# A change to a kernel

A Trainium2 kernel in raw Bass. Each change is traced through the code before it is run; then its result is given, and at the end why.

## The inputs

From the reference program:

~~~python
D_MODEL = 1024
BATCH = 1
SEQ = 128
DEPTH = 1
DEC_BATCH = 1
DEC_SEQ = 512
PAST_LEN = 128
GRID_W = 64
RMS_EPS = 1e-6
S5_WIDTH = D_MODEL // 2
S5_GROUP = 16
S5_GROUPS = S5_WIDTH // S5_GROUP
S5_STATE = 64
HG_HEADS = 4
HG_DK = 128
HG_DV = (D_MODEL // 2) // HG_HEADS
HG_WIDTH = HG_HEADS * HG_DV
HG_KW = HG_HEADS * HG_DK
HG_CHUNK = 64
N_EXPERTS = 16
N_GROUPS = 4
EXPERTS_PER_GROUP = N_EXPERTS // N_GROUPS
TOP_K = 2
D_FF = D_MODEL
MOE_BLOCK = 128
IN_COLS = S5_WIDTH + 3 * HG_KW + 2 * HG_WIDTH + 2 * D_MODEL
IN_SPLITS = (S5_WIDTH, S5_WIDTH + HG_KW, S5_WIDTH + 2 * HG_KW, S5_WIDTH + 3 * HG_KW,
             S5_WIDTH + 3 * HG_KW + HG_WIDTH, S5_WIDTH + 3 * HG_KW + 2 * HG_WIDTH,
             S5_WIDTH + 3 * HG_KW + 2 * HG_WIDTH + D_MODEL)
kernel_name = 'hybrid_s5_hgrn2_moe_diffusion_step'
~~~

The reference program's inputs, by name, type and shape:

~~~text
x_prompt: float32 [1, 128, 1024]
x_sample: float32 [1, 512, 1024]
state_s5_re: float32 [1, 1, 2, 32, 64]
state_s5_im: float32 [1, 1, 2, 32, 64]
state_hg: float32 [1, 1, 2, 4, 128, 128]
c: float32 [1, 1024]
c_ctx: float32 [1024]
w_ada: float32 [1, 1024, 6144]
b_ada: float32 [1, 6144]
norm1_w: float32 [1, 1024]
norm2_w: float32 [1, 1024]
w_in: float32 [1, 1024, 5120]
s5_lam_re: float32 [1, 2, 32, 64]
s5_lam_im: float32 [1, 2, 32, 64]
s5_log_step: float32 [1, 2, 32]
s5_b_re: float32 [1, 32, 64, 16]
s5_b_im: float32 [1, 32, 64, 16]
s5_c_re: float32 [1, 32, 16, 64]
s5_c_im: float32 [1, 32, 16, 64]
s5_d: float32 [1, 32, 16]
s5_w_glu: float32 [1, 512, 512]
s5_b_glu: float32 [1, 512]
hg_lb_logits: float32 [1, 2, 512]
hg_norm_w: float32 [1, 512]
w_br_s5: float32 [1, 512, 1024]
w_br_hg: float32 [1, 512, 1024]
w_out: float32 [1, 1024, 1024]
router_w: float32 [1024, 16]
router_b: float32 [16]
moe_w_gate: float32 [1, 16, 1024, 1024]
moe_w_up: float32 [1, 16, 1024, 1024]
moe_w_down: float32 [1, 16, 1024, 1024]
norm_f_w: float32 [1024]
~~~

## The kernel

This version passes the check below. Parts that the changes do not touch are left out, as marked.

~~~python
import itertools
import numpy as np
import concourse.bass as bass
from concourse import mybir
from contextlib import ExitStack
F32 = mybir.dt.float32
I32 = mybir.dt.int32
U8 = mybir.dt.uint8
ALU = mybir.AluOpType
ACT = mybir.ActivationFunctionType
AX = mybir.AxisListType
P = 128
D = 1024
KD = D // P
SAMPLE = 512
# ... lines 16 to 18 left out
CH = TOK // P
SCH = SAMPLE // P
EPS = 1e-6
BLK = 8
NB = TOK // BLK
# ... lines 24 to 31 left out
HEADS = 4
LEVELS = 7
SMALL_LEVELS = 5
TILE = 32
EXPERTS, EGROUPS, EPG = 16, 4, 4
MB = 64
OVER = (2 * TOK - EXPERTS) // MB
NBLK = EXPERTS + OVER
X_ROWS = (NBLK + 2) * MB
Y_ROWS = NBLK * MB
DFF = 1024
KF = DFF // P
STAGED = 4
# ... lines 45 to 61 left out
SMALL_COLS = _at
# ... lines 63 to 65 left out
def hybrid_step(nc, x_t, x_rows, pos_rows, small, const, masks, stream, w_out, norm_f, hg_state, router_w,
                w_gate, w_up, w_down, y_rows, s5_new, hg_new):
    ctx = ExitStack()
    with ctx:
        def sem(name):
            return ctx.enter_context(nc.semaphore(name))
        base = nc.sbuf_base
        base = (base + 63) // 64 * 64
        def at(name, offset, shape, dt=F32):
            return nc.alloc_sbuf_tensor_at(name, shape, dt, offset=base + offset)
        top = [0]
# ... lines 77 to 83 left out
        sm = put("small_params", [P, SMALL_COLS])
# ... lines 85 to 105 left out
        ring0 = top[0]
        ring = put("weight_ring", [P, RING, KD, P])
        qs0 = top[0]
# ... lines 109 to 123 left out
        end = top[0]
        top[0] = end + 2048
# ... lines 126 to 157 left out
        gates = at("gates", qs0 + 20480, [P, 2, 2, 2, HALF])
        mtmp = at("merge_tmp", qs0 + 30720, [P, 2, HALF])
        diag = at("row_diag", qs0 + 33280, [P, 2, 512])
        a2_row = at("scale2_row", pool0, [P, 2, D])
        b2_row = at("shift2_row", pool0 + 8192, [P, 2, D])
        wo = at("w_out_sb", pool0 + 30720, [P, KD, D])
        xp = at("x_and_pos", pool0 + 63488, [P, 2, 2, D])
        x2 = at("x2", small_end, [P, CH, D])
# ... lines 166 to 178 stand in the diff
        ada_rows2 = [ada_rows, ada_rows_b]
        rt = at("router_tiles", gone, [P, 24, CH * EXPERTS])
        rcmp = at("router_compare", gone + 24 * 320, [P, 2, CH * EXPERTS * EPG])
        rint = at("router_ints", gone + 24 * 320 + 2560, [P, 80], I32)
        rw_scaled = at("router_w_scaled", end + 4096, [P, 2, KD, 32])
        rw_shift = at("router_w_shift", end + 6144, [P, KD, 2, EXPERTS])
        rbias = at("router_bias", end + 7168, [P, 2, EXPERTS])
        raw = at("router_raw", end + 7296, [P, CH, EXPERTS])
        part = at("router_parts", end + 7616, [P, 2, P])
        assert end + 7616 + 1024 <= top[0]
# ... lines 189 to 195 stand in the diff
        y_blk = at("y_block", qs0 + 8192, [P, 512])
        silu = at("silu_tmp", qs0 + 10240, [P, 2, MB])
# ... lines 198 to 207 stand in the diff
        def pair(job):
            n = job % 3
            return ps[:, 2 * n:2 * n + 2, 0:HALF]
        def pair_flat(job):
            n = job % 3
            return ps[:, 2 * n:2 * n + 2, :]
        def bank(job):
            return ps[:, 6 + job % 2, :]
        u_dram = nc.dram_tensor("u_scratch", [4, P, BLK, NB], F32, kind="Internal").ap()
        g_dram = nc.dram_tensor("g_scratch", [GROUPS, GC, BLK, NB], F32, kind="Internal").ap()
        x_sorted = nc.dram_tensor("x_sorted", [X_ROWS, D], F32, kind="Internal").ap()
# ... lines 219 to 231 left out
        h2_ready = sem("h2_ready")
        x_scattered = sem("x_scattered")
        gu_in = [sem(f"gu_in{s}") for s in range(KF)]
        dn_in = [sem(f"dn_in{s}") for s in range(KF)]
        stage_in = [sem(f"stage_in{s}") for s in range(STAGED)]
# ... lines 237 to 242 left out
        down_done = sem("down_done")
# ... lines 244 to 251 left out
        zeroed = sem("zeroed")
# ... lines 253 to 265 left out
        x_blk_in = sem("x_blk_in")
        y_copied = sem("y_copied")
        xt_done = sem("xt_done")
        y_stored = sem("y_stored")
        y_zeroed = sem("y_zeroed")
# ... lines 271 to 276 stand in the diff
        y_last_ready = sem("y_last_ready")
        summed = sem("summed")
        c_ready = sem("c_ready")
# ... lines 280 to 292 left out
        for_dve = sem("for_dve")
        dve_took = sem("dve_took")
# ... lines 295 to 298 left out
        xt_copied = sem("xt_copied")
        silu_ready = sem("silu_ready")
# ... lines 301 to 315 left out
        prod_ready = sem("prod_ready")
        n = 0
        A = {}
        for name, count in (("ada1a", 2), ("ss1", 1), ("ada1b", 2), ("u", 4), ("v", 5), ("gt", 8), ("x", 8), ("ff", 4), ("fb_a", 2),
                            ("mid", 34), ("head", 9), ("gate", 12), ("h2t", 10)):
            A[name] = n
            n += count
# ... lines 323 to 329 stand in the diff
            a, m = SMALL[name]
            return sm[:, a:a + m]
# ... lines 332 to 334 left out
        def bc(ap, axis, m):
            shape = list(ap.shape)
            return ap.unsqueeze(axis).broadcast_to(tuple(shape[:axis] + [m] + shape[axis:]))
        ident, ones = con("ident"), con("ones")
# ... lines 339 to 342 left out
        IN_MERGE = 12
        Y_ZERO = (EXPERTS - 2) * MB
        ZEROED = 16 * ((X_ROWS + P - 1) // P + (Y_ROWS - Y_ZERO + P - 1) // P - 2)
# ... lines 346 to 356 left out
        HEAD_JOBS = "G0 S0 S1 G1 S2 S3 G2 S4 G3".split()
        def gate_job(n):
            return A["head"] + HEAD_JOBS.index(f"G{n}") if n < 4 else A["gate"] + n - 4
        def squares_job(c):
# ... lines 361 to 371 stand in the diff
            return V["att"] + ATT_JOBS.index(name)
        TILE_CHUNKS = ((0, 3), (3, CH))
# ... lines 374 to 378 left out
        def _(sp):
            sp.dma_start(sm[:, :], small).then_inc(small_in, 16)
# ... lines 381 to 394 left out
            sp.dma_start(wo[:, :, :], w_out).then_inc(wo_in, 16)
# ... lines 396 to 401 left out
            def first_expert(slots):
                for n in slots:
# ... lines 404 to 429 stand in the diff
                for s in range(staged):
                    sp.wait_ge(slot_filled, n * STAGED + (s + 1 - STAGED))
                    sp.dma_start(stage[s], (w_gate, w_up)[s % 2][bass.ds(e, 1), s // 2, :, :, :]
                                 .rearrange("a p k c -> p (a k c)")).then_inc(stage_in[s], 16)
                sp.wait_ge(gu_done, b * KF + (staged // 2 + 1))
                sp.sem_inc(gate_free, 1)
                for f in range(staged // 2, KF):
                    if f > staged // 2:
                        sp.wait_ge(gu_done, b * KF + (f + 1))
# ... lines 439 to 442 left out
                for f in range(KF):
                    sp.wait_ge(down_done, b * KF + (f + 1))
# ... lines 445 to 467 left out
        def _(pool):
            steps = [0]
            def done(ins):
                steps[0] += 1
                ins.then_inc(pool_step, 1)
                pool.wait_ge(pool_step, steps[0])
# ... lines 474 to 484 left out
            for r in range(0, X_ROWS, P):
                n = min(P, X_ROWS - r)
                pool.dma_start(x_sorted[r:r + n, :].rearrange("r (h d) -> r h d", h=2), bc(zero[0:n, :], 1, 2))\
                    .then_inc(zeroed, 16)
            for r in range(Y_ZERO, Y_ROWS, P):
                n = min(P, Y_ROWS - r)
                pool.dma_start(y_sorted[r:r + n, :].rearrange("r (h d) -> r h d", h=2), bc(zero[0:n, :], 1, 2))\
                    .then_inc(zeroed if r < Y_ROWS - 2 * P else y_zeroed, 16)
            pool.wait_ge(zeroed, ZEROED)
            pool.wait_ge(y_zeroed, 32)
# ... lines 495 to 507 left out
            pool.wait_ge(for_dve, att_job("N31") + 1)
# ... lines 509 to 516 left out
            pool.wait_ge(zeroed, ZEROED)
            pool.wait_ge(dest_ready, 1)
            pool.wait_ge(h2_ready, CH)
            for c in range(CH):
                for j in range(2):
                    pool.indirect_dma_start(out=x_sorted, out_offset=bass.IndirectOffsetOnAxis(ap=dest(c, j), axis=0),
                                            in_=h2[:, c, :], in_offset=None).then_inc(x_scattered, 16)
            pool.wait_ge(route_ready, 1)
            pool.sem_inc(y_copied, 1)
# ... lines 526 to 528 left out
            with pool.Fori(1, EXPERTS - 1) as n:
                b = pool.value_load(rint[0:1, bass.ds(n + START, 1)], min_val=0, max_val=NBLK)
                for s in range(STAGED):
# ... lines 532 to 534 left out
                    if s % 2 == 0:
                        pool.wait_ge(gu_done, b * KF + (f + 1))
# ... lines 537 to 540 left out
            pool.wait_ge(y_stored, stored * 32 + 32)
# ... lines 542 to 551 left out
        def _(act):
# ... lines 553 to 557 left out
            nc.scalar.activation(lt[:, 2, :], par("log_step"), ACT.Exp).then_inc(step_ready, 1)
            act.wait_ge(lb_sub, 1)
            nc.scalar.activation(lb[:, :], lb[:, :], ACT.Exp).then_inc(lb_exp, 1)
            def take(job, out, func, src=None, **kw):
                act.wait_ge(for_act, job + 1)
                nc.scalar.activation(out, pair(job) if src is None else src, func, **kw).then_inc(act_took, 1)
# ... lines 564 to 575 left out
            nc.scalar.activation(rms[:, :, :], pair(A["ss1"]), ACT.Ln, scale=1.0 / D, bias=eps).then_inc(rms_log, 1)
# ... lines 577 to 605 left out
            for n in range(8):
# ... lines 607 to 609 left out
                src = pair(job).rearrange("p a (i b) -> p a i b", b=NB)
# ... lines 611 to 614 left out
                nc.scalar.activation(xh[:, SB + 1:NB + 1, c0:c0 + 8].rearrange("p s (a i) -> p a i s", a=2), two,
                                     ACT.Copy).then_inc(act_took, 1)
# ... lines 617 to 631 left out
            def take_ada(i):
                if i >= 2:
                    act.wait_ge(for_dve, att_job(f"S{i - 2}") + 1)
# ... lines 635 to 638 left out
            def join(level, pieces):
                half = 1 << level
                for p in pieces:
                    src, to = ((kd[0], k_both), (kd[1], k_both), (qd[0], q_both), (qd[1], q_both))[p]
                    side = (0, 1, 1, 0)[p]
                    act.wait_ge(piece_ready[p], level + 1)
                    if level >= 2 and p == 0:
                        act.wait_ge(for_dve, att_job(f"N{level - 2}1") + 1)
                    nc.scalar.activation(sides(to[level % 2], half)[side], sides(src, half)[side], ACT.Copy)\
                        .then_inc(both_ready, 1)
            def take_keys(d):
                for n in range(4):
                    job = mid_job("FR"[d], n)
                    if d == 1 and n == 0:
                        act.wait_ge(for_dve, att_job("KF3") + 1)
# ... lines 654 to 693 left out
            def square_o(c):
                act.wait_ge(for_dve, V["o"] + c + 1)
                nc.scalar.activation(o_sq[:, c % 2, :, :], bank(V["o"] + c).rearrange("p (h t) -> p h t", h=HEADS),
                                     ACT.Square).then_inc(osq_ready, 1)
            def rstd_o(*chunks):
                for c in chunks:
                    if c >= 2:
                        act.wait_ge(dve_took, V["o"] + c - 1)
# ... lines 702 to 723 left out
            for n in range(4, 2 * KD):
                act.wait_ge(dve_took, br_job(n - 4, 1) + 1)
# ... lines 726 to 739 left out
            def take_logit(c):
                job = h2_job("L", c)
                if c >= 2:
                    act.wait_ge(for_dve, wo_job(f"S{c - 2}") + 1)
# ... lines 744 to 761 left out
            nc.scalar.activation(rt[:, 0, :], raw[:, :, :].rearrange("p c e -> p (c e)"), ACT.Sigmoid).then_inc(logit_in, 1)
            act.wait_ge(route_ready, 1)
            last2 = act.value_load(rint[0:1, LAST2:LAST2 + 1], min_val=EXPERTS - 2, max_val=NBLK - 2)
# ... lines 765 to 778 stand in the diff
                    nc.scalar.activation(silu[:, f % 2, :], ps[:, f % 2, 0:MB], ACT.Silu).then_inc(silu_ready, 1)
            take_gates(lambda f: f, range(1))
            with act.Fori(0, NBLK) as i:
                with act.If(i < last2):
                    take_gates(lambda f: i * KF + f, range(1, KF))
                    act.wait_ge(xt_done, i + 2)
                    copy_x()
                    act.dma_start(x_blk[0:MB, :], x_sorted[bass.ds(i * MB + 2 * MB, MB), :]).then_inc(x_blk_in, 16)
                    take_gates(lambda f: i * KF + (KF + f), range(1))
                    act.wait_ge(y_copied, i + 2)
                    for half in range(2):
                        act.dma_start(y_sorted[bass.ds(i * MB, MB), 512 * half:512 * half + 512],
                                      y_blk[MB * half:MB * half + MB, :]).then_inc(y_stored, 16)
                act.nop()
            for u in range(2):
                take_gates(lambda f: last2 * KF + (u * KF + f), range(1, KF))
                act.wait_ge(xt_done, last2 + (u + 2))
                copy_x()
# ... lines 797 to 803 stand in the diff
                nc.scalar.activation(fsq[:, :], fin[c][:, :], ACT.Square, accum_out=rms2[:, 16 + c:17 + c])\
                    .then_inc(fss_sum, 1)
                act.wait_ge(fss_sum, c + 1)
                nc.scalar.activation(rms2[:, 24 + c:25 + c], rms2[:, 16 + c:17 + c], ACT.Sqrt, scale=1.0 / D, bias=eps)\
                    .then_inc(fss_ready, 1)
        @block.vector
        def _(dve):
            steps = [0]
            vec = nc.vector
            def note(ins):
                steps[0] += 1
                ins.then_inc(dve_step, 1)
            def settle():
                dve.wait_ge(dve_step, steps[0])
            def done(ins):
                note(ins)
                settle()
            def took(ins, job):
                ins.then_inc(dve_took, 1)
                dve.wait_ge(dve_took, job + 1)
            def pos_add():
                xs = x_tt[:, :, 0:SAMPLE].rearrange("p k (r c) -> p k r c", c=64)
                row = bc(par("pos_row").rearrange("p (k r) -> p k r", r=8), 3, 64)
# ... lines 827 to 831 left out
            def norm2(c):
# ... lines 833 to 837 left out
                vec.tensor_tensor(h2[:, c, :], h2[:, c, :], b2_row[:, cv, :], ALU.add).then_inc(h2_ready, 1)
# ... lines 839 to 847 left out
            vec.tensor_tensor(lb[:, :], par("lb_logits"), par("lb_logits"), ALU.subtract).then_inc(lb_sub, 1)
# ... lines 849 to 917 left out
            def vectors(job, j0, count):
                dve.wait_ge(for_dve, job + 1)
                bias = bc(par("b_ada")[:, j0:j0 + count], 2, 2)
                src = bank(job)[:, 0:2 * count].rearrange("p (j v) -> p j v", v=2)
# ... lines 922 to 952 left out
            def take_kernels():
                for n in range(4):
                    job = V["k"] + n
                    dve.wait_ge(for_dve, job + 1)
                    src = bank(job).rearrange("p (j d c) -> p j d c", j=2, d=2)
# ... lines 958 to 1002 left out
            vec.nop().then_inc(scan_done, 1)
# ... lines 1004 to 1014 left out
            def gate_s5(m):
                dve.wait_ge(act_took, mid_job("G", m) + 1)
                out = y_s5[:, m, :].rearrange("p (b t) -> p t b", t=BLK)
                src = g_t[:, m, :].rearrange("p (t b) -> p t b", t=BLK)
                gate = sig_glu[:, :, :].rearrange("p a n -> p (a n)").rearrange("p (t b) -> p t b", t=BLK)
                vec.tensor_tensor(out, src, gate, ALU.mult).then_inc(glu_used, 1)
# ... lines 1021 to 1046 left out
            def take_diagonal():
                for a, (c0, c1) in enumerate(TILE_CHUNKS):
                    job = att_job(f"D{a}")
                    n = (c1 - c0) * HEADS
                    dve.wait_ge(for_dve, job + 1)
# ... lines 1052 to 1054 left out
            def take_small(level):
                dve.wait_ge(mask_ready, 1)
                for a, (c0, c1) in enumerate(TILE_CHUNKS):
                    job = att_job(f"N{level}{a}")
                    n = (c1 - c0) * HEADS
                    dve.wait_ge(for_dve, job + 1)
                    took(vec.copy_predicated(att_d[:, c0:c1, :, :].rearrange("p c h t -> p (c h) t"),
                                             bc(mask[:, level, :], 1, n), compact(job, c1 - c0)), job)
            def take_tiles():
                for a, (c0, c1) in enumerate(TILE_CHUNKS):
                    job = att_job(f"N5{a}")
                    dve.wait_ge(for_dve, job + 1)
                    src = compact(job, c1 - c0)
                    for j in range(4):
                        rows, to = slice(TILE * j, TILE * j + TILE), TILE * (j ^ 1)
# ... lines 1070 to 1072 left out
            def take_halves():
                for a, (c0, c1) in enumerate(HALF_CHUNKS):
                    job = att_job(f"N6{a}")
                    dve.wait_ge(for_dve, job + 1)
                    src = bank(job)[:, 0:(c1 - c0) * HEADS * 64].rearrange("p (n t) -> p n t", t=64)
                    for j in range(2):
                        rows, to = slice(64 * j, 64 * j + 64), 64 * (1 - j)
# ... lines 1080 to 1082 left out
            def add_states(d):
                for n, c in enumerate(KV_CHUNKS[d]):
                    job = att_job(("KF", "KB")[d] + str(n))
                    dve.wait_ge(for_dve, job + 1)
                    src = bank(job).rearrange("p (h v) -> p h v", h=HEADS)
                    if c == SCH:
                        last = vec.tensor_copy(st[:, d, SCH, :, :], src)
                    else:
                        to = c + 1 if d == 0 else c - 1
# ... lines 1092 to 1134 left out
            vec.nop().then_inc(y_s5_ready, 1)
# ... lines 1136 to 1150 left out
            vec.nop().then_inc(dec_ready, 1)
# ... lines 1152 to 1156 left out
            vec.nop().then_inc(att_ready, 1)
# ... lines 1158 to 1164 left out
            vec.nop().then_inc(states_ready, 1)
            dve.wait_ge(act_took, mid_job("O", 3) + 1)
            for c in range(CH):
                job = V["o"] + c
                dve.wait_ge(rstd_ready, c + 1)
                dve.wait_ge(for_dve, job + 1)
                took(vec.tensor_tensor(o_sb[:, :, :], bank(job).rearrange("p (h t) -> p h t", h=HEADS),
                                       orms[:, c % 2, :, :], ALU.mult), job)
                for h in range(HEADS):
                    last = vec.scalar_tensor_tensor(y_hg[:, h, c * P:(c + 1) * P], o_sb[:, h, :],
                                                    par("hg_norm")[:, h:h + 1], g_hg[:, h, c * P:(c + 1) * P],
                                                    ALU.mult, ALU.mult)
                last.then_inc(y_hg_ready, 1)
                dve.wait_ge(y_hg_ready, c + 1)
            ROWS = ((g1_row, mod[:, 16:24, :]), (a2_row, scale2[:, :, :]), (b2_row, mod[:, 24:32, :]),
# ... lines 1180 to 1187 stand in the diff
                dve.wait_ge(for_dve, job + 1)
                took(vec.tensor_copy(ROWS[n // 4][0][:, n // 2 % 2, 512 * (n % 2):512 * (n % 2) + 512], bank(job)), job)
            dve.wait_ge(rw_in, 16)
# ... lines 1191 to 1196 left out
            for m in range(KD):
                for w in range(2):
                    dve.wait_ge(act_took, gate_job(2 * m + w) + 1)
                    for a in range(2):
                        job = br_job(2 * m + w, a)
                        dve.wait_ge(for_dve, job + 1)
# ... lines 1203 to 1205 left out
                    if n < IN_MERGE:
                        take_row(n)
                        if n + 1 < IN_MERGE:
                            make_diag(n + 1)
                vec.tensor_tensor(merged[:, m, :], merged[:, m, :], mtmp[:, :, :].rearrange("p a t -> p (a t)"),
                                  ALU.add).then_inc(merged_ready, 1)
                dve.wait_ge(merged_ready, m + 1)
# ... lines 1213 to 1218 stand in the diff
                dve.wait_ge(for_dve, job + 1)
                took(vec.scalar_tensor_tensor(raw[:, c, :], bank(job)[:, 0:EXPERTS], rms2[:, 8 + c:9 + c],
                                              rbias[:, cv, :], ALU.mult, ALU.add), job)
            for c in range(CH):
# ... lines 1223 to 1225 left out
                    done(vec.tensor_tensor(xp[:, c % 2, 0, :], xp[:, c % 2, 0, :], xp[:, c % 2, 1, :], ALU.add))
                for half in range(2):
                    job = wo_job(f"W{c}{half}")
# ... lines 1229 to 1235 stand in the diff
                    scale_logit(2)
                    scale_logit(3)
                norm2(c)
            scale_logit(CH - 1)
            vec.nop().then_inc(raw_logit, 1)
            def tile3(n, m=EXPERTS):
                return rt[:, n, 0:CH * m].rearrange("p (c e) -> p c e", c=CH)
            N_SC, N_SEL, N_RANK, N_GS, N_GR, N_M, N_W, N_D5, N_POS, N_CAR, N_CNT, N_OV, N_INC, N_OB, N_START, \
                N_AFTER, N_ROW, N_T1, N_T2, N_A, N_B = range(21)
# ... lines 1245 to 1275 left out
            dve.wait_ge(for_dve, job + 1)
            pre = bank(job)
            note(vec.tensor_copy(rt[:, N_T2, :], pre[:, 80:160]))
            took(vec.tensor_copy(rt[:, N_POS, :], pre[:, 0:80]), job)
            settle()
            for c in range(1, CH):
                if c == 1:
                    done(vec.tensor_copy(tile3(N_CAR)[:, 1, :], tile3(N_T2)[:, 0, :]))
                else:
                    done(vec.tensor_tensor(tile3(N_CAR)[:, c, :], tile3(N_CAR)[:, c - 1, :], tile3(N_T2)[:, c - 1, :],
# ... lines 1286 to 1291 stand in the diff
            done(vec.tensor_scalar(ov, cnt, 1.0 / MB, None, ALU.mult))
            done(vec.tensor_tensor(over, bc(ov, 2, more), bc(par("count")[:, 1:1 + more], 1, EXPERTS), ALU.is_gt))
            done(vec.tensor_reduce(ov, over, AX.X, ALU.add))
            place, key, turn = (rt[:, N_GR, 20 + 16 * j:36 + 16 * j] for j in range(3))
            ids = par("count")[:, 0:EXPERTS]
            sq1, sq2 = (rcmp[:, j, 0:EXPERTS * EXPERTS].rearrange("p (e o) -> p e o", e=EXPERTS) for j in range(2))
            done(vec.scalar_tensor_tensor(key, cnt, float(EXPERTS), ids, ALU.mult, ALU.add))
# ... lines 1299 to 1321 left out
            vec.tensor_copy(rint[:, DEST:DEST + 2 * CH], rt[:, N_D5, 0:10]).then_inc(dest_ready, 1)
# ... lines 1323 to 1333 left out
            note(vec.tensor_copy(rint[:, TOTAL:TOTAL + 1], ob[:, 0:1]))
            note(vec.tensor_copy(rint[:, EXPERT:EXPERT + EXPERTS], key))
            done(vec.tensor_scalar(rint[:, START:START + EXPERTS], turn, -1.0, None, ALU.add))
# ... lines 1337 to 1366 stand in the diff
                j = part % 2
                row = got[2 * (c % 3) + j]
                if part == 0:
                    dve.wait_ge(got_in[c], 32)
                if part < 2:
                    note(vec.scalar_tensor_tensor(row, row, rt[:, N_GS, 20 + 5 * j + c:21 + 5 * j + c],
# ... lines 1373 to 1375 left out
                note(vec.tensor_tensor(x2[:, c, :], x2[:, c, :], row, ALU.add))
                if part == 3:
                    settle()
                    vec.nop().then_inc(got_used, 1)
            def take_last(u, cv):
                for half in range(2):
                    rows = slice(MB * half, MB * half + MB)
# ... lines 1383 to 1389 stand in the diff
                        vec.tensor_tensor(act_t[:, f, :], silu[:, f % 2, :], ps[:, 2 + f % 2, 0:MB], ALU.mult)\
                            .then_inc(prod_ready, 1)
                    dve.wait_ge(down_done, i * KF + KF)
                    dve.wait_ge(y_stored, i * 32 + 32)
                    vec.tensor_copy(y_blk[:, :], ps[:, 4, :]).then_inc(y_copied, 1)
                dve.nop()
            added = [0]
            for u, (beside, behind) in enumerate(((0, 6), (8, 6))):
                for f in range(KF):
                    dve.wait_ge(silu_ready, last2 * KF + (u * KF + f + 1))
                    vec.tensor_tensor(act_t[:, f, :], silu[:, f % 2, :], ps[:, 2 + f % 2, 0:MB], ALU.mult)\
                        .then_inc(prod_ready, 1)
# ... lines 1402 to 1407 left out
                dve.wait_ge(down_done, last2 * KF + (u * KF + KF))
# ... lines 1409 to 1411 left out
                vec.nop().then_inc(y_copied, 1)
# ... lines 1413 to 1420 left out
        def _(pe):
            mm = nc.tensor.matmul
# ... lines 1423 to 1425 left out
            def dve_bank(job):
                if job >= 2:
                    pe.wait_ge(dve_took, job - 1)
# ... lines 1429 to 1486 left out
            def outputs(c):
# ... lines 1488 to 1496 left out
                last.then_inc(for_dve, 1)
# ... lines 1498 to 1524 left out
            last.then_inc(for_dve, 1)
# ... lines 1526 to 1565 left out
            for n in range(4):
# ... lines 1567 to 1582 left out
                last.then_inc(for_dve, 1)
# ... lines 1584 to 1630 left out
            def select2(i):
                job = att_job(f"S{i}")
                dve_bank(job)
                select(job, mid_job("E", i), ada_rows2[i % 2], 0, GRP).then_inc(for_dve, 1)
            def out_gate(i, a):
                half_project(mid_job("O", i), T_G[i], a)
            def tile_products(name, keys, queries):
                for a, (c0, c1) in enumerate(TILE_CHUNKS):
# ... lines 1639 to 1647 left out
                    last.then_inc(for_dve, 1)
# ... lines 1649 to 1654 left out
            def across(name, chunks, size):
                for a, (c0, c1) in enumerate(chunks):
# ... lines 1657 to 1667 left out
                    last.then_inc(for_dve, 1)
# ... lines 1669 to 1679 left out
            def key_values(d):
                for n, c in enumerate(KV_CHUNKS[d]):
# ... lines 1682 to 1689 left out
                    last.then_inc(for_dve, 1)
# ... lines 1691 to 1705 left out
            tile_products("D", k_sum, q)
# ... lines 1707 to 1764 left out
            head_squares(4)
            gate(3, (1,))
            def spread(n):
# ... lines 1768 to 1774 stand in the diff
                    if m >= 2:
                        gate(2 * m + w)
                    if m == 0 and w == 1:
                        pe.wait_ge(y_hg_ready, CH)
                    br = tile(T_MERGE + 3 * m + 1)
                    y = y_s5 if w == 0 else y_hg
                    for a in range(2):
# ... lines 1782 to 1788 left out
                        last.then_inc(for_dve, 1)
# ... lines 1790 to 1792 left out
            pe.wait_ge(for_dve, br_job(15, 1) + 1)
            pe.nop().then_inc(tile_used, owed[0])
# ... lines 1795 to 1812 left out
            def sums(c):
# ... lines 1814 to 1816 left out
                mm(bank(job)[:, 0:EXPERTS], part[:, c % 2, :], con("ident32")[:, 0:EXPERTS], start=True, stop=True)\
                    .then_inc(for_dve, 1)
# ... lines 1819 to 1824 left out
            last.then_inc(for_dve, 1)
            pe.wait_ge(wo_in, 16)
            pe.wait_ge(merged_ready, KD)
            for c in range(CH):
                for half in range(2):
                    job = wo_job(f"W{c}{half}")
                    dve_bank(job)
                    for k in range(KD):
# ... lines 1833 to 1838 stand in the diff
                            turn_h2(c - 1)
                    elif half == 1 and 1 <= c < CH - 1:
                        turn_h2(c - 1)
# ... lines 1842 to 1848 left out
            sums(4)
            pe.wait_ge(sel_ready, 1)
            job = V["prefix"]
# ... lines 1852 to 1875 stand in the diff
                    pe.wait_ge(xt_copied, i + 1)
                    def down(f):
                        pe.wait_ge(prod_ready, i * KF + f + 1)
                        pe.wait_ge(dn_in[f], e * 16 + 16)
                        if f == 0:
                            pe.wait_ge(y_copied, i + 1)
# ... lines 1882 to 1885 left out
                        last.then_inc(down_done, 1)
                    for f in range(KF):
                        if f < STAGED // 2:
                            pe.wait_ge(slot_filled, e * STAGED + (2 * f + 2))
                        else:
                            pe.wait_ge(gu_in[f], e * 32 + 32)
                        if f >= 2:
                            pe.wait_ge(prod_ready, i * KF + f - 1)
                        for w in range(2):
                            for k in range(KD):
                                for g in range(2):
                                    cols = slice(64 * g, 64 * g + 64)
                                    last = mm(ps[cols, 2 * w + f % 2, 0:MB], w_slot[3 * f + w][:, k, cols],
                                              x_blk_t[:, k, :], start=(k == 0), stop=(k == KD - 1))
# ... lines 1900 to 1910 stand in the diff
                for half in range(2):
                    rows = slice(MB * half, MB * half + MB)
                    last = mm(ps[:, 2 * (c % 2) + half, :], pick_t[rows, u, c, :], y_last[rows, u, cv, :],
# ... lines 1914 to 1939 left out
        half = 1 << l
        masks[:, l] = (s // (2 * half) == t // (2 * half)) & (s // half != t // half)
    return cst, masks
def _positions():
# ... lines 1944 to 1949 left out
    row, col = embed(SAMPLE // grid_w), embed(grid_w)
    full = np.concatenate([np.repeat(row, grid_w, axis=0), np.tile(col, (SAMPLE // grid_w, 1))], axis=-1)
    return row, col, full
def kernel(**inputs):
# ... lines 1954 to 1957 left out
    row, col, full = _positions()
# ... lines 1959 to 1965 left out
        at, n = SMALL[name]
# ... lines 1967 to 1997 left out
    br = np.concatenate([_tiles(a["w_br_s5"][0], KD), _tiles(a["w_br_hg"][0], KD)], axis=2)
# ... lines 1999 to 2036 left out
~~~

## The check

Each version is built for the chip and then run in the instruction-level simulator with its race detector on. The run must end, and the outputs must be finite and agree with the reference within bounds. A version can fail by a data race, a semaphore race, a deadlock, NaN or inf, wrong values, a read of memory that it has not written, or a refusal by the build. The simulator fills memory that was never written with NaN and refuses most reads of bytes that still belong to an earlier tile.

## Change 1, to the kernel above

~~~diff
--- before.py
+++ after.py
@@ -166,13 +166,13 @@
         g2_row = at("gate2_row", ring0, [P, 2, D])
         nf_row = at("norm_f_row", ring0 + 8192, [P, D])
         g1_row = at("gate1_row", gone, [P, 2, D])
-        diag2 = at("row_diag2", ring0 + 12288, [P, 2, 512])
         h2 = at("h2", qs0 + 20480, [P, CH, D])
         h2_t = [at(f"h2_t{c}", ring0 + 12288 + 4096 * c if c < 3 else pool0 + 16384 + 4096 * (c - 3), [P, KD, P])
                 for c in range(CH)]
         zero = at("zero", end, [P, 512])
-        pick = at("last_tokens", ring0 + 12288, [P, 2, CH, 2, MB])
-        pick_t = at("last_tokens_t", ring0 + 17408, [P, 2, CH, P])
+        pick = at("last_tokens", ring0 + 17408, [P, 2, CH, 2, MB])
+        pick0 = at("first_tokens", ring0 + 22528, [P, CH, MB])
+        pick_t = at("last_tokens_t", qs0, [P, 2, CH, P])
         ada_rows = at("ada_rows", end, [P, GRP * P])
         assert base + end + 2048 <= nc.sbuf_usable_end
         ada_rows1 = [at(f"ada_rows1_{i}", pool0 + 2048 * i, [P, GRP * P]) for i in range(4)]
@@ -189,7 +189,7 @@
         rms2 = at("row_rms", gone + 24 * 320 + 2560 + 320, [P, 8 * CH])
         rw = at("router_w_sb", gone + 24 * 320 + 2560 + 512, [P, KD, EXPERTS])
         assert gone + 24 * 320 + 2560 + 512 + 512 <= small_end
-        w_slot = [at(f"expert_w{s}", end - (s + 1) * 4096, [P, KD, P]) for s in range(3 * KF)]
+        w_slot = [at(f"expert_w{s}", end - s * 4096, [P, KD, P]) for s in range(3 * KF)]
         x_blk = at("x_block", qs0, [P, D])
         x_blk_t = at("x_block_t", qs0 + 4096, [P, KD, MB])
         act_t = at("act_t", qs0 + 6144, [P, KF, MB])
@@ -198,10 +198,10 @@
         y_last = at("y_last", qs0 + 10752, [P, 2, 2, 512])
         got = [at(f"gathered{i}", qs0 + 20480 + i * 4096, [P, D])[:, :] for i in range(4)]
         b_at = SMALL["b_re"][0]
-        stage = [at("staged0", end, [P, D])[:, :], at("staged1", end + 4096, [P, D])[:, :], sm[:, b_at:b_at + D],
+        stage = [at("staged0", qs0 + 36864, [P, D])[:, :], at("staged1", end + 4096, [P, D])[:, :], sm[:, b_at:b_at + D],
                  at("staged3", ring0 + 12288, [P, D])[:, :]]
         got += [stage[2], stage[3]]
-        assert end + 8192 <= top[0] and len(stage) == STAGED
+        assert end + 8192 <= top[0] and len(stage) == STAGED and qs0 + 40960 <= end - 23 * 4096
         fin = [at(f"final{i}", pool0 + (10 + i) * 4096, [P, D]) for i in range(CH)]
         fsq = at("final_sq", pool0 + 15 * 4096, [P, D])
         ps = ctx.enter_context(nc.psum_tensor("ps", [P, 8, 512], F32))
@@ -271,6 +271,7 @@
         blocks_done = sem("blocks_done")
         got_in = [sem(f"got_in{s}") for s in range(CH)]
         pick_ready = sem("pick_ready")
+        pick0_ready = sem("pick0_ready")
         pick_turned = sem("pick_turned")
         pick_taken = sem("pick_taken")
         got_used = sem("got_used")
@@ -323,7 +324,7 @@
         n = 0
         V = {}
         for name, count in (("ada1", 1), ("k", 4), ("att", 33), ("o", 5),
-                            ("br", 44), ("wo", 16), ("prefix", 1), ("row", 4)):
+                            ("br", 44), ("wo", 20), ("prefix", 1)):
             V[name] = n
             n += count
         def par(name):
@@ -361,11 +362,11 @@
             return A["head"] + HEAD_JOBS.index(f"S{c}")
         def br_job(q, a):
             return V["br"] + 2 * q + min(q, IN_MERGE) + a
-        WO_JOBS = "BIAS W00 W01 W10 W11 W20 W21 S0 W30 W31 S1 W40 W41 S2 S3 S4".split()
+        WO_JOBS = "BIAS W00 R12 W01 R13 W10 R14 W11 R15 W20 W21 S0 W30 W31 S1 W40 W41 S2 S3 S4".split()
         def wo_job(name):
             return V["wo"] + WO_JOBS.index(name)
         def row_job(n):
-            return br_job(n, 2) if n < IN_MERGE else V["row"] + n - IN_MERGE
+            return br_job(n, 2) if n < IN_MERGE else wo_job(f"R{n}")
         ATT_JOBS = ("D0 D1 S0 N00 N01 S1 N10 N11 N20 N21 S2 N30 N31 S3 N40 N41 S4 N50 N51 S5 N60 N61 N62 S6 "
                     "KF0 KF1 KF2 KF3 S7 KB0 KB1 KB2 KB3").split()
         def att_job(name):
@@ -404,26 +405,25 @@
                     f, kind = n // 3, n % 3
                     sp.dma_start(w_slot[n][:, :, :], (w_gate, w_up, w_down)[kind][0, f, :, :, :])\
                         .then_inc(dn_in[f] if kind == 2 else gu_in[f], 16)
-            first_expert(range(0, 3))
+            sp.wait_ge(zeroed, ZEROED)
+            sp.wait_ge(y_zeroed, 32)
+            first_expert(range(0, 4))
             for c in range(2, CH):
                 sp.wait_ge(x2_ready, c - 1)
                 sp.dma_start(xp[:, c % 2, 0, :], x_rows[c, :, :]).then_inc(xp_in[c % 2], 16)
                 if c < SCH:
                     sp.dma_start(xp[:, c % 2, 1, :], pos_rows[c, :, :]).then_inc(xp_in[c % 2], 16)
             sp.wait_ge(for_dve, wo_job("W41") + 1)
-            first_expert(range(8, 17))
+            first_expert(range(9, 18))
             sp.wait_ge(x2_ready, CH)
-            first_expert(range(3, 8))
+            first_expert(range(4, 9))
             sp.wait_ge(h2_ready, CH)
-            first_expert(range(19, 23))
+            first_expert(range(21, 24))
             sp.wait_ge(act_took, h2_job("L", CH - 1) + 1)
-            first_expert(range(17, 19))
+            first_expert(range(18, 21))
             sp.wait_ge(x_scattered, 16 * 2 * CH)
-            first_expert(range(23, 24))
+            sp.dma_start(x_blk[0:MB, :], x_sorted[MB:2 * MB, :]).then_inc(x_blk_in, 16)
             sp.wait_ge(route_ready, 1)
-            sp.wait_ge(zeroed, ZEROED)
-            sp.wait_ge(y_zeroed, 32)
-            sp.wait_ge(pick_turned, 1)
             def next_expert(n, staged):
                 b = sp.value_load(rint[0:1, bass.ds(n + START, 1)], min_val=0, max_val=NBLK)
                 e = sp.value_load(rint[0:1, bass.ds(n + EXPERT, 1)], min_val=0, max_val=EXPERTS - 1)
@@ -765,14 +765,11 @@
             def copy_x():
                 nc.scalar.activation(x_blk_t[:, :, :].rearrange("p k t -> p (k t)"), ps[:, 6, :], ACT.Copy)\
                     .then_inc(xt_copied, 1)
-            act.wait_ge(x_scattered, 16 * 2 * CH)
             act.wait_ge(zeroed, ZEROED)
             act.wait_ge(y_zeroed, 32)
             act.sem_inc(y_stored, 32)
-            act.dma_start(x_blk[0:MB, :], x_sorted[0:MB, :]).then_inc(x_blk_in, 16)
             act.wait_ge(xt_done, 1)
             copy_x()
-            act.dma_start(x_blk[0:MB, :], x_sorted[MB:2 * MB, :]).then_inc(x_blk_in, 16)
             def take_gates(of, fs):
                 for f in fs:
                     act.wait_ge(gu_done, of(f + 1))
@@ -797,7 +794,12 @@
                 act.dma_start(x_blk[0:MB, :], x_sorted[bass.ds(last2 * MB + (u + 2) * MB, MB), :]).then_inc(x_blk_in, 16)
                 if u == 0:
                     take_gates(lambda f: last2 * KF + (KF + f), range(1))
-            act.wait_ge(x_blk_in, last2 * 16 + 64)
+            act.wait_ge(x_blk_in, last2 * 16 + 48)
+            act.wait_ge(pick_turned, 1)
+            turned = pick_t[:, :, :, :].rearrange("p u c t -> p (u c t)")
+            nc.scalar.activation(turned[:, 0:512], ps[:, 7, :], ACT.Copy)
+            nc.scalar.activation(turned[:, 512:1024], ps[:, 5, :], ACT.Copy)
+            nc.scalar.activation(turned[:, 1024:1280], ps[:, 6, 0:256], ACT.Copy).then_inc(pick_taken, 1)
             nc.scalar.activation(rms2[:, 32:33], eps, ACT.Sqrt)
             for c in range(CH):
                 act.wait_ge(x3_ready, c + 1)
@@ -1180,8 +1182,7 @@
                     (g2_row, mod[:, 40:48, :]))
             def make_diag(n):
                 src = ROWS[n // 4][1][:, 4 * (n % 2):4 * (n % 2) + 4, n // 2 % 2]
-                to = diag if n < IN_MERGE else diag2
-                vec.tensor_tensor(to[:, n % 2, :].rearrange("p (k t) -> p k t", k=4), bc(ident, 1, 4), bc(src, 2, P),
+                vec.tensor_tensor(diag[:, n % 2, :].rearrange("p (k t) -> p k t", k=4), bc(ident, 1, 4), bc(src, 2, P),
                                   ALU.mult).then_inc(row_diag, 1)
             def take_row(n):
                 job = row_job(n)
@@ -1213,6 +1214,7 @@
             job = wo_job("BIAS")
             dve.wait_ge(for_dve, job + 1)
             took(vec.tensor_copy(rbias[:, :, :].rearrange("p v e -> p (v e)"), bank(job)[:, 0:2 * EXPERTS]), job)
+            make_diag(IN_MERGE)
             def scale_logit(c):
                 cv = 0 if c < SCH else 1
                 job = wo_job(f"S{c}")
@@ -1229,7 +1231,14 @@
                     cols = slice(512 * half, 512 * half + 512)
                     dve.wait_ge(for_dve, job + 1)
                     took(vec.tensor_tensor(x2[:, c, cols], bank(job), g1_row[:, cv, cols], ALU.mult), job)
+                    if c < 2 and half == 0:
+                        take_row(IN_MERGE + 2 * c)
+                        make_diag(IN_MERGE + 2 * c + 1)
                 vec.tensor_tensor(x2[:, c, :], x2[:, c, :], xp[:, c % 2, 0, :], ALU.add).then_inc(x2_ready, 1)
+                if c < 2:
+                    take_row(IN_MERGE + 2 * c + 1)
+                if c == 0:
+                    make_diag(IN_MERGE + 2)
                 if 2 <= c < CH - 1:
                     scale_logit(c - 2)
                 elif c == CH - 1:
@@ -1286,6 +1295,11 @@
                                            ALU.add))
             note(vec.tensor_tensor(rt[:, N_CNT, 0:16], tile3(N_CAR)[:, CH - 1, :], tile3(N_T2)[:, CH - 1, :], ALU.add))
             done(vec.tensor_tensor(tile3(N_POS)[:, 1:, :], tile3(N_POS)[:, 1:, :], tile3(N_CAR)[:, 1:, :], ALU.add))
+            note(vec.tensor_tensor(pick0[:, :, :], bc(par("count")[:, 0:MB], 1, CH), bc(tile3(N_POS)[:, :, 0], 2, MB),
+                                   ALU.is_equal))
+            settle()
+            vec.tensor_tensor(pick0[:, :, :], pick0[:, :, :], bc(tile3(N_M)[:, :, 0], 2, MB), ALU.mult)\
+                .then_inc(pick0_ready, 1)
             cnt, ov, inc, ob, start, after = (rt[:, n, 0:16] for n in (N_CNT, N_OV, N_INC, N_OB, N_START, N_AFTER))
             more = TOK // MB - 1
             over = rcmp[:, 0, 0:EXPERTS * more].rearrange("p (e j) -> p e j", e=EXPERTS)
@@ -1337,30 +1351,23 @@
             note(vec.tensor_scalar(rint[:, LAST2:LAST2 + 1], ob[:, 0:1], -2.0, None, ALU.add))
             done(vec.tensor_scalar(rt[:, N_D5, 10:11], ob[:, 0:1], float(-MB), float(2 * MB), ALU.mult, ALU.add))
             vec.nop().then_inc(route_ready, 1)
-            make_diag(IN_MERGE)
-            for n in range(IN_MERGE, 16):
-                if n + 1 < 16:
-                    make_diag(n + 1)
-                take_row(n)
-            done(vec.tensor_tensor(rt[:, N_A, 0:10], rt[:, N_D5, 0:10],
-                                   rt[:, N_D5, 10:11].broadcast_to((P, 10)), ALU.add))
-            done(vec.tensor_scalar(rt[:, N_A, 10:20], rt[:, N_A, 0:10], float(-MB), None, ALU.add))
             slots = bc(par("count")[:, 0:MB], 1, CH)
             hit1, hit2 = (rcmp[:, j, :].rearrange("p (c t) -> p c t", c=CH) for j in range(2))
-            for u in range(2):
+            def last_places():
+                done(vec.tensor_tensor(rt[:, N_A, 0:10], rt[:, N_D5, 0:10],
+                                       rt[:, N_D5, 10:11].broadcast_to((P, 10)), ALU.add))
+                note(vec.tensor_scalar(rt[:, N_A, 10:20], rt[:, N_A, 0:10], float(-MB), None, ALU.add))
+            def last_hits(u):
+                settle()
                 note(vec.tensor_tensor(hit1, slots, bc(rt[:, N_A, 10 * u:10 * u + 5], 2, MB), ALU.is_equal))
                 done(vec.tensor_tensor(hit2, slots, bc(rt[:, N_A, 10 * u + 5:10 * u + 10], 2, MB), ALU.is_equal))
                 note(vec.tensor_tensor(hit1, hit1, bc(rt[:, N_GS, 20:25], 2, MB), ALU.mult))
-                done(vec.tensor_tensor(hit2, hit2, bc(rt[:, N_GS, 25:30], 2, MB), ALU.mult))
+                note(vec.tensor_tensor(hit2, hit2, bc(rt[:, N_GS, 25:30], 2, MB), ALU.mult))
+            def last_pick(u):
+                settle()
                 note(vec.tensor_tensor(pick[:, u, :, 0, :], hit1, hit2, ALU.add))
-                done(vec.tensor_tensor(pick[:, u, :, 1, :], hit1, hit2, ALU.add))
-            vec.nop().then_inc(pick_ready, 1)
+                note(vec.tensor_tensor(pick[:, u, :, 1, :], hit1, hit2, ALU.add))
             last2 = dve.value_load(rint[0:1, LAST2:LAST2 + 1], min_val=EXPERTS - 2, max_val=NBLK - 2)
-            dve.wait_ge(pick_turned, 1)
-            turned = pick_t[:, :, :, :].rearrange("p u c t -> p (u c t)")
-            vec.tensor_copy(turned[:, 0:512], ps[:, 7, :])
-            vec.tensor_copy(turned[:, 512:1024], ps[:, 5, :])
-            vec.tensor_copy(turned[:, 1024:1280], ps[:, 4, 0:256]).then_inc(pick_taken, 1)
             def add_gathered(n):
                 c, part = n // 4, n % 4
                 cv = 0 if c < SCH else 1
@@ -1383,7 +1390,26 @@
                     last = vec.tensor_tensor(y_last[rows, u, cv, :], ps[rows, 4, :],
                                              g2_row[rows, cv, 512 * half:512 * half + 512], ALU.mult)
                 last.then_inc(y_last_ready, 1)
-            with dve.Fori(0, NBLK) as i:
+            for f in range(KF):
+                dve.wait_ge(silu_ready, f + 1)
+                vec.tensor_tensor(act_t[:, f, :], silu[:, f % 2, :], ps[:, 2 + f % 2, 0:MB], ALU.mult)\
+                    .then_inc(prod_ready, 1)
+                if f == 1:
+                    last_places()
+                elif f == 2:
+                    last_hits(0)
+                elif f == 3:
+                    last_pick(0)
+                elif f == 4:
+                    last_hits(1)
+                elif f == 5:
+                    last_pick(1)
+            settle()
+            vec.nop().then_inc(pick_ready, 1)
+            dve.wait_ge(down_done, KF)
+            dve.wait_ge(y_stored, 32)
+            vec.tensor_copy(y_blk[:, :], ps[:, 4, :]).then_inc(y_copied, 1)
+            with dve.Fori(1, NBLK) as i:
                 with dve.If(i < last2):
                     for f in range(KF):
                         dve.wait_ge(silu_ready, i * KF + f + 1)
@@ -1768,7 +1794,7 @@
                 job = row_job(n)
                 pe.wait_ge(row_diag, n + 1)
                 dve_bank(job)
-                mm(bank(job), ones, (diag if n < IN_MERGE else diag2)[:, n % 2, :], start=True, stop=True).then_inc(for_dve, 1)
+                mm(bank(job), ones, diag[:, n % 2, :], start=True, stop=True).then_inc(for_dve, 1)
             pe.wait_ge(y_s5_ready, 1)
             for m in range(KD):
                 for w in range(2):
@@ -1833,6 +1859,8 @@
                         last = mm(bank(job), merged[:, k, c * P:(c + 1) * P], wo[:, k, 512 * half:512 * half + 512],
                                   start=(k == 0), stop=(k == KD - 1))
                     last.then_inc(for_dve, 1)
+                    if c < 2:
+                        spread(IN_MERGE + 2 * c + half)
                     if half == 0 and c >= 2:
                         logits(c - 2)
                         if c == CH - 1:
@@ -1852,24 +1880,20 @@
             dve_bank(job)
             mm(bank(job)[:, 0:80], con("before"), rt[:, 5, :], start=True, stop=True)
             mm(bank(job)[:, 80:160], ones, rt[:, 5, :], start=True, stop=True).then_inc(for_dve, 1)
-            for n in range(IN_MERGE, 16):
-                spread(n)
+            pe.wait_ge(h2_ready, CH)
+            pe.wait_ge(pick0_ready, 1)
+            for k in range(KD):
+                for c in range(CH):
+                    last = mm(ps[:, 6, k * MB:(k + 1) * MB], h2[:, c, k * P:(k + 1) * P], pick0[:, c, :], start=(c == 0),
+                              stop=(c == CH - 1))
+            last.then_inc(xt_done, 1)
             pe.wait_ge(route_ready, 1)
-            pe.wait_ge(dve_took, row_job(15) + 1)
             blocks = pe.value_load(rint[0:1, TOTAL:TOTAL + 1], min_val=EXPERTS, max_val=NBLK)
             def transpose_x():
                 for k in range(KD):
                     last = nc.tensor.transpose(ps[:, 6, k * MB:(k + 1) * MB], x_blk[0:MB, k * P:(k + 1) * P],
                                                ident[0:MB, 0:MB])
                 last.then_inc(xt_done, 1)
-            pe.wait_ge(pick_ready, 1)
-            for n in range(2 * CH):
-                last = nc.tensor.transpose(ps[:, (7, 5, 4)[n // 4], (n % 4) * P:(n % 4 + 1) * P],
-                                           pick[:, n // CH, n % CH, :, :].rearrange("p a t -> p (a t)"), ident)
-            last.then_inc(pick_turned, 1)
-            pe.wait_ge(pick_taken, 1)
-            pe.wait_ge(x_blk_in, 16)
-            transpose_x()
             with pe.Fori(0, NBLK) as i:
                 with pe.If(i < blocks):
                     e = pe.value_load(rint[0:1, bass.ds(i, 1)], min_val=0, max_val=EXPERTS - 1)
@@ -1900,11 +1924,19 @@
                         last.then_inc(gu_done, 1)
                     for f in range(KF):
                         if f == KF // 2:
-                            pe.wait_ge(x_blk_in, i * 16 + 32)
+                            pe.wait_ge(x_blk_in, i * 16 + 16)
                         down(f)
                         if f == KF // 2:
                             transpose_x()
                 pe.nop()
+            pe.wait_ge(pick_ready, 1)
+            pe.wait_ge(xt_copied, blocks + 1)
+            pe.nop()
+            for n in range(2 * CH):
+                last = nc.tensor.transpose(ps[:, (7, 5, 6)[n // 4], (n % 4) * P:(n % 4 + 1) * P],
+                                           pick[:, n // CH, n % CH, :, :].rearrange("p a t -> p (a t)"), ident)
+            last.then_inc(pick_turned, 1)
+            pe.wait_ge(pick_taken, 1)
             def add_last(c, u):
                 cv = 0 if c < SCH else 1
                 pe.wait_ge(y_last_ready, 2 * u + cv + 1)
~~~

### Trace

1. Hunks in order.
 - Allocation: `diag2` goes. `pick` moves to ring0+17408, `pick0` is new at ring0+22528, and `pick_t` moves to qs0.
 - Each `w_slot` rises by 4096, and `staged0` moves to qs0+36864.
 - New semaphore `pick0_ready`. Four row jobs move into `WO_JOBS`.
 - SP: waits on `zeroed`/`y_zeroed` come earlier, expert ranges shift, SP loads `x_blk` block 1, and the `pick_turned` wait goes.
 - ACT: its two first `x_blk` loads go; it copies `pick_t` at the end.
 - DVE: rows run inside the W loop, `pick0` is built, block 0 is peeled, and `pick` is built beside it.
 - PE: `spread` is interleaved, matmuls on `pick0` fill bank 6, and the `pick` transposes move behind the block loop into banks 7, 5, 6.

2. Job numbering. `WO_JOBS` now holds 20 names, matching `("wo", 20)`. V: ada1 0, k 1, att 5, o 38, br 43, wo 87, prefix 107. The prefix bank is 6+107%2=7. PE order W00, R12, W01, R13, W10, R14, W11, R15, W20 equals the list order, and DVE takes them in that order, so `dve_took` counts agree.

3. Can the row chain lock? DVE makes diagonal 12 after BIAS, takes W00, takes R12, makes 13, takes W01, takes R13, makes 14, takes W10, takes R14, makes 15, takes W11, takes R15. PE's R13 waits `row_diag` 14, made before DVE waits on W01. R14 waits 15, made in c=0. Neither waits on something behind itself. `diag[0]` is rewritten for 14 only after R12 was taken.

4. Does `diag` collide with `h2`? It covers qs0+33280..37376, inside h2 chunks 3 and 4. R15 is taken before `norm2(1)`; chunk 3 is written two trips later. `g2_row` at ring0..8192 is written after W00 and R12 completed on PE, hence after the merge matmuls; MATMULs complete in order by the Trainium skill's TensorE page.

5. `w_slot` bytes. New slots 9..17 sit where 8..16 sat, under the same wait; 4..8 where 3..7 sat; 21..23 where 20..22 sat. 18..20 sit where 17..19 sat, the last now loaded later. Slot 0 covers end..end+4096, over `zero` at end..end+2048. Its readers, the zeroing DMAs, are covered by `sp.wait_ge(zeroed, ZEROED)` and `y_zeroed` 32. What occupies end+2048..4096, and SP's waits before this point, are in left-out lines. `rw_scaled` begins at end+4096, so it is clear.

6. `x_blk_in`. SP adds 16 for block 1; ACT adds 16 per trip for `last2` trips, then 32: total last2*16+48, the new final wait. PE trip 0 waits 16, a middle trip 7 waits 128, the last trip last2+1 waits last2*16+32. ACT's load in trip 0 waits `xt_done` 2, which follows PE's wait for 16, so increments stay ordered.

7. First block input. `mm(ps[:, 6, k*MB:(k+1)*MB], h2[:, c, k*P:(k+1)*P], pick0[:, c, :])` contracts tokens, gives 128x64, and fills 512 columns, one bank. The eight groups run one after another, each complete before the next start flag, so clearing bits loses nothing. Bank 6 was last job 106, S4, taken by DVE before `pick0_ready`. `pick0` spans ring0+22528..23808, inside `h2_t2`, whose reads precede the logits DVE scaled. It is legal and ordered.

8. `pick_t` at qs0..5120 covers `x_blk` and the first 1024 bytes of `x_blk_t`. ACT waits for the last `x_blk` load and for `pick_turned`, which PE raises behind its last block. Bank 6 is guarded by `xt_copied` blocks+1: one, plus last2, plus two, which is blocks+1. The ACT queue is strict FIFO, and its third copy raises `pick_taken`. This closes.

9. DVE peel. Block 0 waits `silu_ready` 1..8; ACT produces f=0 before its loop and f=1..7 in trip 0, true since last2 is at least 14. `last_hits` and `last_pick` each begin with `settle()`. `pick_ready` follows another. PE asks for it only after its loop, while DVE has already left block 0. No cycle appears.

10. `staged0`: is qs0+36864..40960 free when SP fills it? h2 has five chunks of 4096 from qs0+20480, so chunk 4 is exactly qs0+36864..40960. Its readers are the scatter DMAs, covered by `sp.wait_ge(x_scattered, 16 * 2 * CH)`, and now the step 7 matmuls with c=4, for every k.

11. What orders those matmuls before the DMA into `stage[0]`? After the scatter, SP issues the `x_blk` load and waits `route_ready` 1. The old waits on `zeroed`, `y_zeroed` and `pick_turned` left that place; only the first two were kept, earlier. Inside `next_expert`, two value loads lead straight to `sp.wait_ge(slot_filled, n * STAGED + (s + 1 - STAGED))`; for n=1, s=0 this asks for 1. The `gu_done` wait comes after the staging loop.

12. Could `route_ready` carry the PE order? DVE raises `pick0_ready`, continues routing, then raises `route_ready`. PE's matmuls start on `pick0_ready` and `h2_ready`; their only increment is `xt_done`. No PE job in V follows prefix, so DVE takes nothing from PE in between. PE itself waits on `route_ready` after the matmuls, the opposite direction. ACT waits `xt_done` 1, but that is not SP.

13. Could `slot_filled` carry it? PE needs 2 and 4 of it for expert 0 before gate products 0 and 1, so four increments for expert 0 must come before block 0 begins. The incrementing lines are left out, as are the `next_expert` calls. From the printed lines, the n=1, s=0 threshold is met by an expert-0 increment, which concerns expert-0 weights and not the `h2` reads. No printed line joins `xt_done` to SP.

14. Other stages: `staged3` at ring0+12288..16384 ends below `pick` and `pick0`. `staged1` keeps its place behind `route_ready`. Whether `staged2` in `sm` touches `count`, now read during block 0, depends on the unseen `SMALL` layout.

15. Weighing: numbering, counts and bank use close, and no deadlock shows. What stays open is the SP DMA of gate weights into h2 chunk 4 against PE's reads of it for `pick0`. In time the matmuls may well finish during the routing arithmetic, so values could come out right, but nothing printed orders the pair and the detector should report it. The forecast is a data race, with doubt left by the unseen `next_expert` callers and `slot_filled` increments.

Verdict before the run: it fails with a data race (chance of passing: 27 in 100).

### Result

The version failed with a data race.

~~~text
RaceCondition: Single-core race (core 0)
WRITE(staged0_183) without proper synchronization with prior op READ(h2_124) which is PE instruction #2825, but this WRITE is only synchronized with PE instructions through #2800. The current op is SDMA packets on HWDGE queue of SP (qSPDynamicHW) engines 0,1,2,3,4,5,6,7,8,9,10,11,12,13,14,15 (#137 on engine 0).
Prior Instruction I-6488 :  PE Matmult out=[dt.float32@ps_set+3328:[[4096, 128], [1, 64]]] in=[dt.float32@first_tokens_132_set+256:[[320, 128], [1, 64]], dt.float32@h2_124_set+4608:[[5120, 128], [1, 128]]] start_tensor_calc=False stop_tensor_calc=True tile_size=(128, 128) tile_position=(0, 0) 
Current Instruction I-367 :  SP DMACopy out=[dt.float32@staged0_183_set:[[1024, 128], [1, 1024]], R64[SP_bcreg0_lo:SP_bcreg0_hi]] in=[dt.float32@in_w_gate_set:R[SP_tmp_365][[1024, 128], [1, 1024]], R64[SP_bcreg0_lo:SP_bcreg0_hi]] queue=qSPDynamicHW mode=Copy oob_is_err=True cce_op=AluOpType.bypass single_packet=False ant_dge_precooked=True  update:S[stage_in0]+=16
~~~

## Trying a fix

Step 11 found this fault. I-367 is SP's `stage[0]` load; I-6488 reads h2 at 4608 = 4*1024 + 512, so c=4, k=4, with bank 6 as output. SP needs PE's whole group: `xt_done` 1, raised by its last matmul, supplies that before any staging.

~~~diff
--- before.py
+++ after.py
@@ -425,4 +425,5 @@
             sp.dma_start(x_blk[0:MB, :], x_sorted[MB:2 * MB, :]).then_inc(x_blk_in, 16)
             sp.wait_ge(route_ready, 1)
+            sp.wait_ge(xt_done, 1)
             def next_expert(n, staged):
                 b = sp.value_load(rint[0:1, bass.ds(n + START, 1)], min_val=0, max_val=NBLK)
~~~

The first `xt_done` increment rides on the last of the in-order `pick0` matmuls, so the staged load follows every h2 read. Those matmuls need `h2_ready` and `pick0_ready`, and nothing SP issues later, so no cycle forms; PE's later increments follow the first in order. The remaining risk is a hidden fault later in the run, for example `staged2` in `sm` against the late reads of `count`, or the moved `pick_t`. Chance of passing: 82 in 100.

The patched version passed the check.

The run confirms that waiting for `xt_done` 1 closes the reported pair and that no later fault shows in the simulator; the patched version was not run on a chip. The patch cures the fault. It gives up the overlap of SP's first staged loads with the `pick0` matmuls, and keeps the rest of the change.

## Why change 1 failed

The rule that decides is the message's: a write must be synchronized with the earlier read. The Trainium skill's architecture page calls unsynced concurrent access to one memory a real hazard. Before the change `staged0` lay at `end`, outside `h2`, and SP also waited for `pick_turned`. A chip whose load came early would multiply weights as tokens (not run).

The trace in hindsight. The forecast before the run was right. Steps 10 to 12 decided it, and they hold.

One false detail is in step 13: "four increments for expert 0 must come before block 0 begins". The waits inside the block are 2 before gate product 0 and 4 before product 1, so starting the block needs none.

Step 13's doubt about `slot_filled` is settled by the message: no such chain brought SP past PE #2800. Steps 5 and 14 left bytes at `end`+2048 and the `SMALL` layout to left-out lines; the patched version passed with the one added wait, so in the simulator neither was a fault.

To carry over. When a DMA staging buffer is moved onto a tile that new matmuls also read, check that the DMA is ordered after those matmuls, by a wait of its issuing queue on a semaphore they raise or by a chain of waits through other engines; the wait for the tile's older readers need not cover them.
